# A change to a kernel

A Trainium2 kernel in Tile for eight cores. Each change is traced through the code before it is run; then its result is given, and at the end why.

## The inputs

From the reference program:

~~~python
D_MODEL = 1024
BATCH = 1
SEQ = 1024
DEPTH = 1
CHUNK = 64
D_MIX = D_MODEL
CONV_WIDTH = D_MIX // 2
CONV_GROUPS = 8
CONV_K = 3
HGRN_WIDTH = D_MIX - CONV_WIDTH
HGRN_HEADS = 4
HGRN_DK = HGRN_WIDTH // HGRN_HEADS
HGRN_DV = HGRN_WIDTH // HGRN_HEADS
N_PROJ_SLOTS = 7
PROJ_WIDTH = 3 * CONV_WIDTH + 4 * HGRN_WIDTH
MEM_LEN = 256
XATTN_HEADS = 4
XATTN_HEAD_DIM = D_MODEL // XATTN_HEADS
N_GROUPS = 4
EXPERTS_PER_GROUP = 4
N_EXPERTS = N_GROUPS * EXPERTS_PER_GROUP
TOPK_IN_GROUP = 2
D_EXPERT = D_MODEL // 2
EPS = 1e-6
kernel_name = "hymba_conv_hgrn2_xattn_hiermoe_block"
_drawn_inputs = setup_float32
def setup_float32(seed: int = 0) -> dict:
    key = jax.random.key(0)
    ks = jax.random.split(key, 24)
    f32 = jnp.float32
    def nrm(k, shape, scale):
        return jax.random.normal(k, shape, f32) * scale
    def gain(k, shape):
        return 1.0 + 0.02 * jax.random.normal(k, shape, f32)
    return {
        "x": jax.random.normal(ks[0], (BATCH, SEQ, D_MODEL), f32),
        "mem": jax.random.normal(ks[1], (BATCH, MEM_LEN, D_MODEL), f32),
        "mix_norm": gain(ks[2], (DEPTH, D_MODEL)),
        "w_in": nrm(ks[3], (DEPTH, D_MODEL, PROJ_WIDTH), D_MODEL ** -0.5),
        "conv_w": nrm(ks[4], (DEPTH, CONV_K, CONV_WIDTH), CONV_K ** -0.5),
        "hgrn_lb": jax.random.normal(ks[5], (DEPTH + 1, HGRN_WIDTH), f32),
        "hgrn_norm": gain(ks[6], (DEPTH, HGRN_WIDTH)),
        "w_out": nrm(ks[7], (DEPTH, D_MIX, D_MODEL), D_MIX ** -0.5),
        "xattn_norm": gain(ks[8], (DEPTH, D_MODEL)),
        "mem_norm": gain(ks[9], (DEPTH, D_MODEL)),
        "w_q": nrm(ks[10], (DEPTH, D_MODEL, D_MODEL), D_MODEL ** -0.5),
        "w_kv": nrm(ks[11], (DEPTH, D_MODEL, 2 * D_MODEL), D_MODEL ** -0.5),
        "w_o": nrm(ks[12], (DEPTH, D_MODEL, D_MODEL), D_MODEL ** -0.5),
        "ffn_norm": gain(ks[13], (DEPTH, D_MODEL)),
        "w_group": nrm(ks[14], (DEPTH, D_MODEL, N_GROUPS), D_MODEL ** -0.5),
        "b_group": nrm(ks[15], (DEPTH, N_GROUPS), 0.01),
        "w_expert": nrm(ks[16], (DEPTH, D_MODEL, N_EXPERTS), D_MODEL ** -0.5),
        "b_expert": nrm(ks[17], (DEPTH, N_EXPERTS), 0.01),
        "w_gate": nrm(ks[18], (DEPTH, N_EXPERTS, D_MODEL, D_EXPERT), D_MODEL ** -0.5),
        "w_up": nrm(ks[19], (DEPTH, N_EXPERTS, D_MODEL, D_EXPERT), D_MODEL ** -0.5),
        "w_down": nrm(ks[20], (DEPTH, N_EXPERTS, D_EXPERT, D_MODEL), D_EXPERT ** -0.5),
        "final_norm": gain(ks[21], (D_MODEL,)),
    }
def setup_float32(seed=0):
    import zlib
    import numpy as np
    out = dict(_drawn_inputs(seed))
    spreads = {}
    factors = {'hgrn_norm': 3.512,
     'xattn_norm': 7.599,
     'mem_norm': 8.0,
     'ffn_norm': 2.733,
     'b_group': 64.0,
     'b_expert': 24.082,
     'final_norm': 7.539}
    for name, (base, spread) in spreads.items():
        noise = np.random.default_rng([zlib.crc32(name.encode()), seed]).standard_normal(out[name].shape)
        drawn = base * np.exp(spread * noise) if base else spread * noise
        out[name] = __import__('jax').numpy.asarray(drawn.astype(out[name].dtype))
    for name, factor in factors.items():
        out[name] = (out[name] * factor).astype(out[name].dtype)
    return out
def setup_inputs():
    return {k: jnp.asarray(v).astype(jnp.bfloat16) for k, v in setup_float32(0).items()}
~~~

## The kernel

This version passes the check below. Parts that the changes do not touch are left out, as marked.

~~~python
import numpy as np
import concourse.bass as bass
from concourse import mybir
from concourse.replica_groups import get_cc_xor_peer_info
BF = mybir.dt.bfloat16
FH = mybir.dt.float16
F32 = mybir.dt.float32
ALU = mybir.AluOpType
ACT = mybir.ActivationFunctionType
AX = mybir.AxisListType
GROUP = [list(range(8))]
CORES = ("core_a", "core_b", "hbm")
EPS = 1e-6
CAP = 32
OV = 16
TAGS = {
    "t4": "memT0 memT1 h1T EA memin mf0 mf1 h1f hid sil og xs0 xs1 ys0 ys1 x1 x2",
    "t2": "ez uu ff lbt lb oml flat0 flat1 flat2 flat3 EDq EDk Xq Xk sg ccs cva wo wq wqT of lbr",
    "t1": "kk pm1 kT qT qs vv ks X1 X2 X3 qe ssend yb EL silr disp wdisp wtmp wdT hnr idf",
    "hx": "h1 h1l h2 h3 h3n cvt hidr mh00 mh01 mh10 mh11 gv vw h2T h3T pe pT yT",
    "xys": "lfh qw",
}
TAG_BUFS = {"t4": 8, "t2": 8, "t1": 10, "hx": 4, "xys": 1}
def input_shard_spec():
    return {
        "x": (None, CORES, None),
        "w_q": (None, "hbm", ("core_a", "core_b")),
        "w_o": (None, ("core_a", "core_b"), "hbm"),
        "w_gate": (None, CORES, None, None),
        "w_up": (None, CORES, None, None),
        "w_down": (None, CORES, None, None),
    }
def _decay_matrices():
    u = np.arange(128)[:, None]
    t = np.arange(128)[None, :]
    mats = []
    for blk in (128, 64, 32):
        base = (t // blk) * blk
        mid = base + blk // 2
# ... lines 40 to 49 left out
    mats.append(np.eye(128, dtype=np.float16))
# ... lines 51 to 54 left out
def _core_table():
    tab = np.zeros((8, 16), np.float32)
    for c in range(8):
        tab[c, :c] = 1.0
        if c:
            tab[c, 8 + c - 1] = 1.0
    return tab
def kernel(tc, ins, outs):
# ... lines 63 to 68 left out
    E = mybir.EngineType
    with tc.tile_pool(name="sb", bufs=1) as sb, tc.tile_pool(name="wp", bufs=7) as wp, tc.tile_pool(
        name="ps", bufs=6, space=bass.MemoryType.PSUM
    ) as psp:
# ... lines 73 to 76 left out
        def T(shape, dt, name):
            if name in tags:
                return sb.tile(shape, dt, name=name, tag=tags[name], bufs=TAG_BUFS[tags[name]])
            return sb.tile(shape, dt, name=name)
        def PS(dt=F32):
            return psp.tile([128, 512 if dt == F32 else 1024], dt, name="ps", tag="ps", bufs=6)
        def RES(name):
            return psp.tile([128, 512], F32, name=name, tag="res", bufs=2)
        blall = T([128, 8, 4], F32, "blall")
        Sall = T([128, 8, 512], FH, "Sall")
        cnall = T([128, 8, 2], F32, "cnall")
        uall = T([128, 8, 8], FH, "uall")
        Gall = [T([128, 8, 512], FH, "Gall%d" % i) for i in range(2)]
        VWall = T([128, 8, 1024], FH, "VWall")
        xrecv = [T([128, 8, 256], FH, "xrecv%d" % i) for i in range(2)]
        yrecv = [T([128, a, d], FH, "yrecv%d" % i) for i, (a, d) in enumerate(((2, 1024), (1, 1024), (1, 512), (1, 512)))]
        ov = VWall[:].rearrange("p a b -> p (a b)").bitcast(BF).rearrange("p (n r d) -> p n r d", n=4, r=8)
        DEP = mybir.DependencyInfo(mybir.DependencyClass.Sync, mybir.DependencyReason.DATA)
        chain = []
        def big(dst, src, behind=None):
            d = nc.sync.dma_start(out=dst, in_=src)
            if behind is not None:
                tc.add_manual_dep(d.ins, behind.name, DEP, reason="leave the queues to the send")
            if len(chain) >= 3:
                tc.add_manual_dep(d.ins, chain[-3].ins.name, DEP, reason="pace the weight loads")
            chain.append(d)
            return d
        V = nc.vector
        A = nc.scalar
        P = nc.gpsimd
        with tc.manual_schedule(engines={E.PE, E.Activation, E.DVE, E.Pool, E.SP}), tc.collective(
            replica_groups=GROUP,
            shared_outs=[t[:] for t in (blall, Sall, uall, *Gall, VWall, cnall, *xrecv, *yrecv)],
            sems=26,
        ) as cc:
            sb_, ss_, su_, sg0, sg1, sv_, sx0, sx1, sy0, sy1, sy2, sy3, *rest = cc.sems
            so_, sn_, sox, soy, sf_ = rest[0:4], rest[4], rest[5], rest[6:8], rest[8:]
            def last():
                t = cc.last_trigger
                return t.ins if hasattr(t, "ins") else t
            def bcast(dst, src, sem, pat="R p f -> S p R f", kind="repeat", after=None):
                cc.remote_dma_broadcast_einops(dst, src, remote_sem=sem, **{kind: pat})
                if after is not None:
                    tc.add_manual_dep(last(), after.ins.name, DEP, reason="send behind the weight loads")
                cc.wait_inc(sem, 16, acquire=[dst])
# ... lines 122 to 125 left out
            def row(i, n):
                s = ins[n][0:1, :] if len(ins[n].shape) == 2 else ins[n][:].unsqueeze(0)
                rows[i] = sb.tile([128, 1024], BF, name="row%d" % i, tag="row", bufs=3)
                nc.sync.dma_start(out=rows[i][:], in_=s.broadcast_to([128, 1024]))
# ... lines 130 to 139 left out
            W = {}
            def load_slot(nm, s):
                W[nm] = wp.tile([128, 8, 512], BF, name="w_" + nm, tag="wbig")
                for i in range(2):
                    big(W[nm][:, i * 4 : i * 4 + 4, :], win[:, i * 4 : i * 4 + 4, s * 512 : (s + 1) * 512])
# ... lines 145 to 153 left out
            wkv = wp.tile([128, 2, 8, 256], BF, name="wkv", tag="wbig")
# ... lines 155 to 163 left out
            wout = [wp.tile([128, 4, 1024], BF, name="wout%d" % i, tag="wbig") for i in range(2)]
# ... lines 165 to 174 left out
            one = epsb[:, 1:2]
            pm1 = T([1, 2, 128], BF, "pm1")
            V.memset(pm1[:, 0, :], 1.0)
            V.memset(pm1[:, 1, :], -1.0)
            Amat = T([128, 4, 128], FH, "Amat")
            V.memset(Amat[:], 0.0)
            zero = Amat[:].rearrange("p h t -> p (h t)")
            iot = T([128, CAP, 16], FH, "iot")
            P.iota(iot[:], pattern=[[1, CAP], [0, 16]], base=-1000, channel_multiplier=0, allow_small_or_imprecise_dtypes=True)
            ident_bf = T([128, 128], BF, "ident_bf")
            P.tensor_copy(ident_bf[:], ident)
            junk = T([128, 1024], BF, "junk")
            ones = T([128, 128], FH, "ones")
            P.memset(ones[:], 1.0)
            idf = T([128, 128], F32, "idf")
            P.tensor_copy(idf[:], ident)
            MM = nc.tensor.matmul
            def warm(p, n):
                for _ in range(n):
                    MM(p[:], lhsT=zero[:, 0:128], rhs=zero, start=True, stop=True)
            def spread(p, i, o=0, sign=0, start=True, stop=True):
                MM(p[:], lhsT=pm1[:, sign, :], rhs=flat[i][:, o : o + 512], start=start, stop=stop)
                return p
            def rstd(src, nm):
                ss = T([128, 1], F32, "ss_" + nm)
                A.activation(junk[:], src, ACT.Square, accum_out=ss[:])
                rs = T([128, 1], F32, "rs_" + nm)
                A.activation(rs[:], ss[:], ACT.Ln, scale=1.0 / 1024, bias=epsb[:, 0:1])
                A.activation(rs[:], rs[:], ACT.Exp, scale=-0.5)
                return ss, rs
            def scaled(src, rs, gi, dst, hh):
                sl = slice(hh * 512, hh * 512 + 512)
                g = gi[hh][:] if isinstance(gi, list) else rows[gi][:, sl]
                V.scalar_tensor_tensor(dst[:, sl], src[:, sl], rs[:], g, ALU.mult, ALU.mult)
            def tposes(src, n, idn=None, dt=FH):
                pt = PS(dt)
                for k in range(n):
                    nc.tensor.transpose(pt[:, k * 128 : (k + 1) * 128], src(k), ident if idn is None else idn)
                return pt
            def v4(pt, a=0, b=4):
                return pt[:, a * 128 : b * 128].rearrange("p (a b) -> p a b", b=128)
            def evac8(pt, dst, n=8):
                half = n // 2
                A.activation(dst(0, half), v4(pt, 0, half), ACT.Copy)
                V.tensor_copy(dst(half, n), v4(pt, half, n))
# ... lines 220 to 259 left out
            for i, ps in ((1, pm), (2, px)):
                rows[i] = sb.tile([128, 1024], BF, name="row%d" % i, tag="row", bufs=3)
# ... lines 262 to 265 left out
            V.tensor_scalar(irr[:, 1:2], irr[:, 0:1], 1.0 / 16, None, ALU.mult)
            def proj(nm, n=2, p=None):
                p = PS() if p is None else p
                for i in range(n):
                    for k in range(8):
                        MM(p[:], lhsT=h1T[:, i, k, :], rhs=W[nm][:, k, :],
                           start=(i == 0 and k == 0), stop=(i == n - 1 and k == 7))
                return p
            def projT(nm, p=None):
                p = PS() if p is None else p
                for a in range(4):
                    for k in range(8):
                        MM(p[:, a * 128 : a * 128 + 128], lhsT=W[nm][:, k, a * 128 : a * 128 + 128],
                           rhs=h1T[:, 0, k, :], start=(k == 0), stop=(k == 7))
                return p
            zf = proj("hf")
            ez = T([128, 512], F32, "ez")
            uu = T([128, 512], F32, "uu")
            ff = T([128, 512], F32, "ff")
            V.tensor_scalar(ez[:], zf[:], -43.0, None, ALU.max)
            A.activation(ez[:], ez[:], ACT.Exp, scale=-1.0)
            A.activation(ez[:], ez[:], ACT.Ln, bias=one)
            A.activation(ez[:], ez[:], ACT.Exp, scale=-1.0)
            zq = proj("hq")
            V.tensor_tensor(uu[:], oml[:], ez[:], ALU.mult)
            V.tensor_tensor(ff[:], uu[:], lb[:], ALU.add)
            kk = T([128, 512], FH, "kk")
            P.tensor_tensor(kk[:], oml[:], uu[:], ALU.subtract)
            ph = spread(RES("ph"), 3)
            hnr = T([128, 512], BF, "hnr")
            V.tensor_copy(hnr[:], ph[:])
            rsm = [rstd(memin[:, 0, :], "m0")[1]]
            A.activation(ff[:], ff[:], ACT.Ln)
            zv = proj("hi", 1)
            qs = T([128, 512], FH, "qs")
            V.tensor_copy(qs[:], zq[:])
            lfh = T([128, 2, 512], FH, "lfh")
            V.tensor_copy(lfh[:, 0, :], ff[:])
            V.tensor_tensor(lfh[:, 1, :], ff[:], lfh[:, 0, :], ALU.subtract)
            vv = T([128, 512], FH, "vv")
            A.activation(vv[:], zv[:], ACT.Copy)
            memT = T([128, 8, 256], FH, "memT0")
            mf = [T([128, 1024], F32, "mf%d" % a) for a in range(2)]
            mh = [T([128, 1024], FH, "mh%d0" % a) for a in range(2)]
            def mem_gain(a):
                for hh in range(2):
                    sl = slice(hh * 512, hh * 512 + 512)
                    P.tensor_tensor(mf[a][:, sl], memin[:, a, sl], rows[1][:, sl], ALU.mult)
            def mem_scale(a):
                for hh in range(2):
                    sl = slice(hh * 512, hh * 512 + 512)
                    A.activation(mh[a][:, sl], mf[a][:, sl], ACT.Copy, scale=rsm[a][:, 0:1])
            def mem_tpose(a):
                pt = tposes(lambda k: mh[a][:, k * 128 : (k + 1) * 128], 8)
                V.tensor_copy(memT[:, :, a * 128 : a * 128 + 128], v4(pt, 0, 8))
            mem_gain(0)
            EA = T([128, 4, 512], FH, "EA")
            blast = T([128, 4], F32, "blast")
            for h in range(4):
                pa = PS()
                for i in range(2):
                    MM(pa[:], lhsT=lfh[:, i, h * 128 : h * 128 + 128], rhs=cm[:, 0:512],
                       start=(i == 0), stop=(i == 1))
                V.tensor_copy(blast[:, h : h + 1], pa[:, 511:512])
                A.activation(EA[:, h, :], pa[:], ACT.Exp)
            bcast(blall[:], blast[:], sb_)
            mem_gain(1)
            pl = PS()
            for i in range(2):
                MM(pl[:], lhsT=cm[:, 640:768], rhs=lfh[:, i, :], start=(i == 0), stop=(i == 1))
            EL = T([128, 512], FH, "EL")
            A.activation(EL[:], pl[:], ACT.Exp)
            ptq = tposes(lambda k: qs[:, k * 128 : (k + 1) * 128], 4)
            ptk = tposes(lambda k: kk[:, k * 128 : (k + 1) * 128], 4)
            qT = T([128, 4, 128], FH, "qT")
            V.tensor_copy(qT[:], v4(ptq))
            kT = T([128, 4, 128], FH, "kT")
            V.tensor_copy(kT[:], v4(ptk))
            ks = T([128, 512], FH, "ks")
            V.tensor_tensor(ks[:], kk[:], EL[:], ALU.mult)
            mem_scale(0)
            pcc = projT("cc")
            pst = PS()
            for h in range(4):
                MM(pst[:, h * 128 : h * 128 + 128], lhsT=ks[:, h * 128 : h * 128 + 128],
                   rhs=vv[:, h * 128 : h * 128 + 128], start=True, stop=True)
            ssend = T([128, 512], FH, "ssend")
            V.tensor_copy(ssend[:], pst[:])
            bcast(Sall[:], ssend[:], ss_)
            X = [T([128, 4, 128], FH, "X%d" % (i + 1)) for i in range(3)]
            for lv, blk in enumerate((128, 64, 32)):
                hb = blk // 2
                e4 = EA[:, :, lv * 128 : lv * 128 + 128].rearrange("p h (b t) -> p h b t", t=blk)
                x4 = X[lv][:].rearrange("p h (b t) -> p h b t", t=blk)
                k4 = kT[:].rearrange("p h (b t) -> p h b t", t=blk)
                q4 = qT[:].rearrange("p h (b t) -> p h b t", t=blk)
                V.tensor_tensor(x4[:, :, :, 0:hb], k4[:, :, :, 0:hb], e4[:, :, :, 0:hb], ALU.mult)
                V.tensor_tensor(x4[:, :, :, hb:blk], q4[:, :, :, hb:blk], e4[:, :, :, hb:blk], ALU.mult)
            pd = PS()
            for h in range(4):
                for i in range(2):
                    MM(pd[:, h * 128 : h * 128 + 128], lhsT=lfh[:, i, h * 128 : h * 128 + 128],
                       rhs=cm[:, 512:640], start=(i == 0), stop=(i == 1))
            rsm.append(rstd(memin[:, 1, :], "m1")[1])
            EDq = T([128, 512], F32, "EDq")
            EDk = T([128, 512], F32, "EDk")
            ccs = T([128, 512], F32, "ccs")
            A.activation(ccs[:], pcc[:], ACT.Copy)
# ... lines 374 to 380 left out
            P.memset(uT[:, :, 0:2], 0.0)
            V.tensor_tensor(uT[:, :, 2:130], ccs[:].rearrange("p (a t) -> p a t", a=4),
                            pcx[:].rearrange("p (a t) -> p a t", a=4), ALU.mult)
            uh = T([128, 8], FH, "uh")
            V.tensor_copy(uh[:].rearrange("p (a t) -> p a t", a=4), uT[:, :, 128:130])
            bcast(uall[:], uh[:], su_)
            pcw = PS(BF)
            nc.tensor.transpose(pcw[:, 0:12], cwr[:], ident_bf[0:12, 0:12])
            cw = T([128, 12], F32, "cw")
            V.tensor_copy(cw[:], pcw[:, 0:12])
            wqT = T([128, 2, 4, 128], BF, "wqT")
            ptw = PS(BF)
            for et in range(2):
                for dtile in range(4):
                    i = et * 4 + dtile
                    nc.tensor.transpose(ptw[:, i * 128 : i * 128 + 128], wq[:, dtile, et * 128 : et * 128 + 128], ident_bf[:])
            A.activation(wqT[:].rearrange("p a b c -> p (a b c)"), ptw[:], ACT.Copy)
            kvT = T([128, 2, 2, 256], FH, "kvT")
            def kvproj(i):
                p = PS()
                nlo = 1
                for et in range(2):
                    for lo in range(nlo):
                        for k in range(8):
                            MM(p[:, et * 256 : et * 256 + 256], lhsT=wkv[:, i, k, et * 128 : et * 128 + 128],
                               rhs=memT[:, k, :], start=(lo == 0 and k == 0), stop=(lo == nlo - 1 and k == 7))
                hi = kvT[:, i].rearrange("p a b -> p (a b)")
                A.activation(hi, p[:], ACT.Copy)
            kvproj(0)
            Xq = T([128, 4, 128], F32, "Xq")
            Xk = T([128, 4, 128], F32, "Xk")
            P.tensor_tensor(Xk[:], kT[:], EDk[:].rearrange("p (h t) -> p h t", h=4), ALU.mult)
            V.tensor_tensor(Xq[:], qT[:], EDq[:].rearrange("p (h t) -> p h t", h=4), ALU.mult)
            qe = T([128, 4, 128], FH, "qe")
            V.tensor_tensor(qe[:], qT[:], EA[:, :, 384:512], ALU.mult)
            wj = T([128, 8, 4], F32, "wj")
            bm = T([128, 8, 4], F32, "bm")
            wjh = T([128, 7, 4], FH, "wjh")
            mskb = msk[:, 0:8].unsqueeze(2).to_broadcast([128, 8, 4])
            P.tensor_tensor(bm[:], blall[:], mskb, ALU.mult)
            P.memset(wj[:], 0.0)
            for j in range(5, -1, -1):
# ... lines 423 to 466 left out
            zg = proj("hg", 1, RES("zg"))
            sg = T([128, 512], F32, "sg")
            V.tensor_scalar(sg[:], zg[:], -43.0, None, ALU.max)
            A.activation(sg[:], sg[:], ACT.Exp, scale=-1.0)
            A.activation(sg[:], sg[:], ACT.Ln, bias=one)
            A.activation(sg[:], sg[:], ACT.Exp, scale=-1.0)
            gv = T([128, 1024], FH, "gv")
            for g in range(2):
                p = PS()
                for i in range(2):
                    dtile = g * 2 + i
                    for j in range(2):
                        et = j % 2
                        MM(p[:, i * 256 : i * 256 + 256], lhsT=wqT[:, et, dtile, :],
                           rhs=kvT[:, 0, et, :], start=(j == 0), stop=(j == 1))
                if g:
                    V.tensor_copy(gv[:, g * 512 : g * 512 + 512], p[:])
                else:
                    A.activation(gv[:, g * 512 : g * 512 + 512], p[:], ACT.Copy)
            for g in range(2):
                bcast(Gall[g][:], gv[:, g * 512 : g * 512 + 512], (sg0, sg1)[g], after=wlast if g == 0 else None)
            V.tensor_tensor(sg[:], sg[:], hnr[:], ALU.mult)
            V.tensor_tensor(sg[:], zg[:], sg[:], ALU.mult)
            po = PS()
            for h in range(4):
                hs = slice(h * 128, h * 128 + 128)
                MM(po[:, hs], lhsT=Amat[:, h, :], rhs=vv[:, hs], start=True, stop=False)
                for j in range(7):
                    MM(po[:, hs], lhsT=qw[:, j, h, :], rhs=Sall[:, j, hs], start=False, stop=(j == 6))
            oss = T([128, 4], F32, "oss")
            ors = T([128, 4], F32, "ors")
            yb = T([128, 512], FH, "yb")
            for h in range(4):
                hs = slice(h * 128, h * 128 + 128)
                A.activation(junk[:, hs], po[:, hs], ACT.Square, accum_out=oss[:, h : h + 1])
            A.activation(ors[:], oss[:], ACT.Ln, scale=1.0 / 128, bias=epsb[:, 0:1])
            A.activation(ors[:], ors[:], ACT.Exp, scale=-0.5)
            pcb = projT("cb")
            vw = T([128, 1024], FH, "vw")
            for mt in range(2):
                p = PS()
                for et in range(2):
                    MM(p[:], lhsT=kvT[:, 1, et, mt * 128 : mt * 128 + 128], rhs=wo[:, et, :],
                       start=(et == 0), stop=(et == 1))
                A.activation(vw[:, mt * 512 : mt * 512 + 512], p[:], ACT.Copy)
            bcast(VWall[:], vw[:], sv_)
            vtrig = last()
            utmp = T([128, 8, 8], F32, "utmp")
            V.tensor_tensor(utmp[:], uall[:], msk[:, 8:16].unsqueeze(2).to_broadcast([128, 8, 8]), ALU.mult)
            usel = T([128, 8], F32, "usel")
            V.tensor_reduce(usel[:], utmp[:].rearrange("p j c -> p c j"), AX.X, ALU.add)
# ... lines 518 to 538 left out
            def load_expert(e, which, behind=None):
                for t, n, p in ((wg, "w_gate", 8), (wu, "w_up", 8), (wd, "w_down", 4)):
                    if n not in which:
                        continue
                    t.append(wp.tile([128, p, 4096 // p], BF, name="%s%d" % (n, e), tag="wbig"))
                    s = ins[n][0, e].rearrange("(k p) f -> p k f", p=128)
                    for i in range(2):
                        sl = slice(i * p // 2, (i + 1) * p // 2)
                        big(t[e][:, sl], s[:, sl], behind)
                        behind = None
            load_expert(0, ("w_gate", "w_up", "w_down"), vtrig)
            xr2 = [RES("xres%d" % n) for n in range(2)]
            PIECES = ((0, 512), (512, 512))
# ... lines 552 to 562 left out
            def square(tiles, n):
                A.activation(junk[:, n * 512 : n * 512 + 512], xr2[n][:], ACT.Square, accum_out=tiles[0][:, n : n + 1])
            def stats(tiles, order):
                ss, b0, rs = tiles
                a, b = order
                V.tensor_scalar(b0[:], ss[:, a : a + 1], 1.0 / 1024, EPS, ALU.mult, ALU.add)
                A.activation(rs[:], ss[:, b : b + 1], ACT.Ln, scale=1.0 / 1024, bias=b0[:, 0:1])
                A.activation(rs[:], rs[:], ACT.Exp, scale=-0.5)
                return rs
            def keep(nm):
                t = T([128, 1024], F32, nm)
                for n in range(2):
                    A.activation(t[:, n * 512 : n * 512 + 512], xr2[n][:], ACT.Copy)
                return t
            def restart(t):
                for n in range(2):
                    MM(xr2[n][:], lhsT=idf[:], rhs=t[:, n * 512 : n * 512 + 512], start=True, stop=False)
# ... lines 580 to 687 left out
            for kh in range(2):
                xs = T([128, 8, 256], FH, "xs%d" % kh)
                xsv = xs[:].rearrange("p s (k c) -> p s k c", k=4)
                for k in range(4):
                    p = PS()
                    kk_ = kh * 4 + k
                    MM(p[:].rearrange("p (e c) -> p e c", e=16), lhsT=h3n[:, kk_ * 128 : kk_ * 128 + 128],
                       rhs=disp[:].rearrange("p c e -> p e c"),
                       start=True, stop=True)
                    pv = p[:].rearrange("p (s c) -> p s c", s=8)
                    if k % 2:
                        V.tensor_copy(xsv[:, :, k, :], pv)
                    else:
                        A.activation(xsv[:, :, k, :], pv, ACT.Copy)
                bcast(xrecv[kh][:], xs[:], (sx0, sx1)[kh], "R p S f -> S p R f", "rearrange")
            load_expert(1, ("w_gate", "w_up", "w_down"), last())
            row(4, "final_norm")
            A.preload_act_table_set("silu_and_others")
            restart(x2)
            pw5 = PS()
            cmx = T([128, 1], F32, "cmx")
            V.tensor_reduce(cmx[:], cnall[:].rearrange("p r c -> p (r c)"), AX.X, ALU.max)
            cmi = T([128, 1], mybir.dt.int32, "cmi")
            V.tensor_copy(cmi[:], cmx[:])
            nmax = nc.values_load(cmi[0:1, 0:1], min_val=0, max_val=128)
            warm(pw5, 3)
            pr_ = T([128, 16], F32, "posr")
            d_ = T([128, 16, CAP], FH, "disp")
            wd_ = T([128, 16, CAP], FH, "wdisp")
            wt_ = T([128, 4, 128], FH, "wtmp")
            wdT_ = T([128, 4, 128], FH, "wdT")
            xy_ = T([128, 4096], FH, "qw")
            x_ = xy_[:].rearrange("p (s f) -> p s f", s=8)
            y_ = xy_[:].rearrange("p (f d) -> p f d", f=4)
            hd_ = T([128, 4, 256], FH, "hidr")
            sl_ = T([128, 256], F32, "silr")
            flat_ = [t[:].rearrange("p a b -> p (a b)") for t in Gall]
            xo_ = flat_[0][:, 0:2048].rearrange("p (r f) -> p r f", r=8)
            yo_ = flat_[1][:, 0:2048].rearrange("p (e d) -> p e d", e=2)
            xso = xy_[:, 0:2048].rearrange("p (s f) -> p s f", s=8)
            yso = xy_[:, 2048:4096].rearrange("p (e d) -> p e d", e=2)
            with tc.If(nmax > CAP):
# ... lines 730 to 732 left out
                for k in range(8):
# ... lines 734 to 736 left out
                    V.tensor_copy(xso.rearrange("p s (k c) -> p s k c", k=8)[:, :, k, :],
                                  p[:, 0 : 16 * OV].rearrange("p (s c) -> p s c", s=8))
                bcast(xo_, xso, sox, "R p S f -> S p R f", "rearrange")
            V.tensor_tensor(ex[:], ex[:], sel[:], ALU.mult)
            V.tensor_reduce(gs[:, 1:2], ex[:], AX.X, ALU.add)
# ... lines 742 to 744 left out
            V.tensor_scalar(w16[:], ex[:], gs[:, 3:4], None, ALU.mult)
            wdisp = T([128, CAP, 16], FH, "wdisp")
            V.tensor_tensor(wdisp[:], disp[:], w16[:].unsqueeze(1).to_broadcast([128, CAP, 16]), ALU.mult)
            wdT = T([128, 4, 128], FH, "wdT")
            wdv = wdisp[:].rearrange("p (h c) (r e) -> p e h r c", e=2, h=2)
            wtmp = T([128, 4, 128], FH, "wtmp")
            for i in range(4):
                V.tensor_copy(wtmp[:, i, :].rearrange("p (r c) -> p r c", r=8), wdv[:, i // 2, i % 2])
            xr = [t[:].rearrange("p r (k e c) -> p r k e c", k=4, e=2) for t in xrecv]
            hid = T([128, 2, 4, 256], FH, "hid")
            sil = T([128, 2, 512], F32, "sil")
            for e in range(2):
                ys = T([128, 2, 1024], FH, "ys%d" % e)
                for fp in range(2):
                    def gu(dst, wt, f, k):
                        MM(dst.rearrange("p (h r c) -> p h r c", h=2, r=8), lhsT=wt[e][:, k, f * 128 : f * 128 + 128],
                           rhs=xr[k // 4][:, :, k % 4, e, :].rearrange("p r (h c) -> p h r c", h=2), start=(k == 0), stop=(k == 7))
                    if e == 0 and fp == 0:
                        four = [[PS(), PS()], [PS(), PS()]]
                        for kh in range(2):
                            for f2 in range(2):
                                for i, wt in enumerate((wg, wu)):
                                    for k in range(4):
                                        gu(four[f2][i][:, 0:256], wt, f2, kh * 4 + k)
# ... lines 769 to 774 left out
                    for dst, wt in ((pg, wg), (pu, wu)):
                        for f2 in range(2):
                            for k in range(8):
                                gu(dst[:, f2 * 256 : f2 * 256 + 256], wt, fp * 2 + f2, k)
                    A.activation(sil[:, fp, :], pg[:], ACT.Silu)
                    V.tensor_tensor(hid[:, e, 2 * fp : 2 * fp + 2, :].rearrange("p a b -> p (a b)"),
                                    sil[:, fp, :], pu[:], ALU.mult)
                for ch in range(2):
                    for n in range(2):
                        p = PS()
                        for f in range(4):
                            MM(p[:], lhsT=hid[:, e, f, ch * 128 : ch * 128 + 128], rhs=wd[e][:, f, n * 512 : n * 512 + 512],
                               start=(f == 0), stop=(f == 3))
                        if e and ch:
                            o = n * 512
                            A.activation(ys[:, ch, o : o + 256], p[:, 0:256], ACT.Copy)
                            V.tensor_copy(ys[:, ch, o + 256 : o + 512], p[:, 256:512])
                            bcast(yrecv[2 + n][:], ys[:, ch : ch + 1, o : o + 512], (sy2, sy3)[n], "R (S a) f d -> S (R a) f d", "rearrange")
                        elif n:
                            V.tensor_copy(ys[:, ch, n * 512 : n * 512 + 512], p[:])
                        else:
                            A.activation(ys[:, ch, n * 512 : n * 512 + 512], p[:], ACT.Copy)
                    if e and not ch:
                        bcast(yrecv[1][:], ys[:, 0:1, :], sy1, "R (S a) f d -> S (R a) f d", "rearrange")
                if e:
                    A.preload_act_table_set("natural_log_exp_and_others")
                else:
                    bcast(yrecv[0][:], ys[:], sy0, "R (S a) f d -> S (R a) f d", "rearrange")
                    pt = tposes(lambda k: wtmp[:, k, :], 4)
                    evac8(pt, lambda a, b: wdT[:, a:b, :], n=4)
            def extra_round(r):
                A.preload_act_table_set("silu_and_others")
                V.tensor_scalar(pr_[:], pos[:], float(-(CAP * r + OV)), None, ALU.add)
                V.tensor_tensor(d_[:], pr_[:].unsqueeze(2).to_broadcast([128, 16, CAP]),
                                iot[:, :, 0].unsqueeze(1).to_broadcast([128, 16, CAP]), ALU.is_equal)
                V.tensor_tensor(wd_[:], d_[:], w16[:].unsqueeze(2).to_broadcast([128, 16, CAP]), ALU.mult)
                xf = Gall[0]
                yf = (Gall[1], Sall)[r % 2]
                xv = x_.rearrange("p s (k c) -> p s k c", k=8)
                for k in range(8):
                    p = PS()
                    MM(p[:], lhsT=h3n[:, k * 128 : k * 128 + 128], rhs=d_[:].rearrange("p e c -> p (e c)"),
                       start=True, stop=True)
                    V.tensor_copy(xv[:, :, k, :], p[:].rearrange("p (s c) -> p s c", s=8))
                bcast(xf[:], x_, sf_[2 * r - 2], "R p S f -> S p R f", "rearrange")
                wv_ = wd_[:].rearrange("p (r e) (h c) -> p e h r c", e=2, h=2)
                for i in range(4):
                    V.tensor_copy(wt_[:, i, :].rearrange("p (r c) -> p r c", r=8), wv_[:, i // 2, i % 2])
                evac8(tposes(lambda k: wt_[:, k, :], 4), lambda a, b: wdT_[:, a:b, :], n=4)
                xr_ = xf[:].rearrange("p r (k e c) -> p r k e c", k=8, e=2)
                for e in range(2):
                    for f in range(4):
                        pg = PS()
                        pu = PS()
                        for dst, wt in ((pg, wg), (pu, wu)):
                            for k in range(8):
                                MM(dst[:, 0:256].rearrange("p (h r c) -> p h r c", h=2, r=8),
                                   lhsT=wt[e][:, k, f * 128 : f * 128 + 128],
                                   rhs=xr_[:, :, k, e, :].rearrange("p r (h c) -> p h r c", h=2), start=(k == 0), stop=(k == 7))
                        A.activation(sl_[:], pg[:, 0:256], ACT.Silu)
                        V.tensor_tensor(hd_[:, f, :], sl_[:], pu[:, 0:256], ALU.mult)
                    for ch in range(2):
                        for n in range(2):
                            p = PS()
                            for f in range(4):
                                MM(p[:], lhsT=hd_[:, f, ch * 128 : ch * 128 + 128], rhs=wd[e][:, f, n * 512 : n * 512 + 512],
                                   start=(f == 0), stop=(f == 3))
                            V.tensor_copy(y_[:, 2 * e + ch, n * 512 : n * 512 + 512], p[:])
                yv = yf[:].rearrange("p a b -> p (a b)").rearrange("p (f d) -> p f d", f=4)
                bcast(yv, y_, sf_[2 * r - 1], "R (S a) f d -> S (R a) f d", "rearrange")
                for n in range(2):
                    for i in range(4):
                        MM(xr2[n][:], lhsT=wdT_[:, i, :], rhs=yv[:, i, n * 512 : n * 512 + 512], start=False, stop=False)
                A.preload_act_table_set("natural_log_exp_and_others")
            def rounds(r):
                extra_round(r)
                if CAP * (r + 1) + OV < 128:
                    with tc.If(nmax > CAP * (r + 1) + OV):
                        rounds(r + 1)
# ... lines 854 to 887 left out
            def combine(e):
                ysrc = lambda i, n: yrecv[2 + n][:, 0] if i == 3 else yrecv[i // 2][:, i % 2, n * 512 : n * 512 + 512]
                for i in (2 * e, 2 * e + 1):
                    for n in range(2):
                        MM(xr2[n][:], lhsT=wdT[:, i, :], rhs=ysrc(i, n),
                           start=False, stop=(i == 3))
# ... lines 894 to 933 left out
~~~

## The check

Each version is built for the chip and then run in the instruction-level simulator with its race detector on. The run must end, and the outputs must be finite and agree with the reference within bounds. A version can fail by a data race, a semaphore race, a deadlock, NaN or inf, wrong values, a read of memory that it has not written, or a refusal by the build. The simulator fills memory that was never written with NaN and refuses most reads of bytes that still belong to an earlier tile. Tile gives a tile its slot at its first write; tiles of one tag take their slots in the order in which the code first writes them, while other ready work may be reordered; a deadlock over slots is found when the kernel is built.

## Change 1, to the kernel above

~~~diff
--- before.py
+++ after.py
@@ -5,6 +5,7 @@
 BF = mybir.dt.bfloat16
 FH = mybir.dt.float16
 F32 = mybir.dt.float32
+FR = mybir.dt.float32r
 ALU = mybir.AluOpType
 ACT = mybir.ActivationFunctionType
 AX = mybir.AxisListType
@@ -14,13 +15,13 @@
 CAP = 32
 OV = 16
 TAGS = {
-    "t4": "memT0 memT1 h1T EA memin mf0 mf1 h1f hid sil og xs0 xs1 ys0 ys1 x1 x2",
-    "t2": "ez uu ff lbt lb oml flat0 flat1 flat2 flat3 EDq EDk Xq Xk sg ccs cva wo wq wqT of lbr",
-    "t1": "kk pm1 kT qT qs vv ks X1 X2 X3 qe ssend yb EL silr disp wdisp wtmp wdT hnr idf",
+    "t4": "memT0 wqT h1T EA memin mf0 mf1 h1f hid sil og xs0 xs1 ys0 ys1 x1 x2",
+    "t2": "ez uu ff lbt lb oml flat0 flat1 flat2 flat3 EDq EDk Xq Xk sg ccs cva wo wq of lbr",
+    "t1": "pm1 X1 X2 qe ssend yb EL silr disp wdisp wtmp wdT hnr idf",
     "hx": "h1 h1l h2 h3 h3n cvt hidr mh00 mh01 mh10 mh11 gv vw h2T h3T pe pT yT",
     "xys": "lfh qw",
 }
-TAG_BUFS = {"t4": 8, "t2": 8, "t1": 10, "hx": 4, "xys": 1}
+TAG_BUFS = {"t4": 8, "t2": 8, "t1": 9, "hx": 4, "xys": 1}
 def input_shard_spec():
     return {
         "x": (None, CORES, None),
@@ -88,7 +89,7 @@
         uall = T([128, 8, 8], FH, "uall")
         Gall = [T([128, 8, 512], FH, "Gall%d" % i) for i in range(2)]
         VWall = T([128, 8, 1024], FH, "VWall")
-        xrecv = [T([128, 8, 256], FH, "xrecv%d" % i) for i in range(2)]
+        xrecv = [Sall[:, 4 * i : 4 * i + 4, :].rearrange("p a b -> p (a b)").rearrange("p (r f) -> p r f", r=8) for i in range(2)]
         yrecv = [T([128, a, d], FH, "yrecv%d" % i) for i, (a, d) in enumerate(((2, 1024), (1, 1024), (1, 512), (1, 512)))]
         ov = VWall[:].rearrange("p a b -> p (a b)").bitcast(BF).rearrange("p (n r d) -> p n r d", n=4, r=8)
         DEP = mybir.DependencyInfo(mybir.DependencyClass.Sync, mybir.DependencyReason.DATA)
@@ -106,7 +107,7 @@
         P = nc.gpsimd
         with tc.manual_schedule(engines={E.PE, E.Activation, E.DVE, E.Pool, E.SP}), tc.collective(
             replica_groups=GROUP,
-            shared_outs=[t[:] for t in (blall, Sall, uall, *Gall, VWall, cnall, *xrecv, *yrecv)],
+            shared_outs=[t[:] for t in (blall, Sall, uall, *Gall, VWall, cnall, *yrecv)],
             sems=26,
         ) as cc:
             sb_, ss_, su_, sg0, sg1, sv_, sx0, sx1, sy0, sy1, sy2, sy3, *rest = cc.sems
@@ -176,9 +177,10 @@
             pm1 = T([1, 2, 128], BF, "pm1")
             V.memset(pm1[:, 0, :], 1.0)
             V.memset(pm1[:, 1, :], -1.0)
-            Amat = T([128, 4, 128], FH, "Amat")
-            V.memset(Amat[:], 0.0)
-            zero = Amat[:].rearrange("p h t -> p (h t)")
+            Amat = T([128, 4, 128], FR, "Amat")
+            zt = T([128, 512], FH, "zt")
+            V.memset(zt[:], 0.0)
+            zero = zt[:]
             iot = T([128, CAP, 16], FH, "iot")
             P.iota(iot[:], pattern=[[1, CAP], [0, 16]], base=-1000, channel_multiplier=0, allow_small_or_imprecise_dtypes=True)
             ident_bf = T([128, 128], BF, "ident_bf")
@@ -186,6 +188,7 @@
             junk = T([128, 1024], BF, "junk")
             ones = T([128, 128], FH, "ones")
             P.memset(ones[:], 1.0)
+            P.memset(Amat[:].bitcast(F32), 0.0)
             idf = T([128, 128], F32, "idf")
             P.tensor_copy(idf[:], ident)
             MM = nc.tensor.matmul
@@ -286,10 +289,15 @@
             A.activation(ez[:], ez[:], ACT.Exp, scale=-1.0)
             A.activation(ez[:], ez[:], ACT.Ln, bias=one)
             A.activation(ez[:], ez[:], ACT.Exp, scale=-1.0)
-            zq = proj("hq")
+            zq = PS()
+            for a in range(4):
+                for i in range(2):
+                    for k in range(8):
+                        MM(zq[:, a * 128 : a * 128 + 128], lhsT=W["hq"][:, k, a * 128 : a * 128 + 128],
+                           rhs=h1T[:, i, k, :], start=(i == 0 and k == 0), stop=(i == 1 and k == 7))
             V.tensor_tensor(uu[:], oml[:], ez[:], ALU.mult)
             V.tensor_tensor(ff[:], uu[:], lb[:], ALU.add)
-            kk = T([128, 512], FH, "kk")
+            kk = T([128, 512], F32, "kk")
             P.tensor_tensor(kk[:], oml[:], uu[:], ALU.subtract)
             ph = spread(RES("ph"), 3)
             hnr = T([128, 512], BF, "hnr")
@@ -297,12 +305,12 @@
             rsm = [rstd(memin[:, 0, :], "m0")[1]]
             A.activation(ff[:], ff[:], ACT.Ln)
             zv = proj("hi", 1)
-            qs = T([128, 512], FH, "qs")
-            V.tensor_copy(qs[:], zq[:])
+            qT = T([128, 4, 128], F32, "qT")
+            V.tensor_copy(qT[:], v4(zq))
             lfh = T([128, 2, 512], FH, "lfh")
             V.tensor_copy(lfh[:, 0, :], ff[:])
             V.tensor_tensor(lfh[:, 1, :], ff[:], lfh[:, 0, :], ALU.subtract)
-            vv = T([128, 512], FH, "vv")
+            vv = T([128, 512], FR, "vv")
             A.activation(vv[:], zv[:], ACT.Copy)
             memT = T([128, 8, 256], FH, "memT0")
             mf = [T([128, 1024], F32, "mf%d" % a) for a in range(2)]
@@ -320,6 +328,7 @@
                 V.tensor_copy(memT[:, :, a * 128 : a * 128 + 128], v4(pt, 0, 8))
             mem_gain(0)
             EA = T([128, 4, 512], FH, "EA")
+            EA2 = T([128, 4, 128], F32, "EA2")
             blast = T([128, 4], F32, "blast")
             for h in range(4):
                 pa = PS()
@@ -328,6 +337,7 @@
                        start=(i == 0), stop=(i == 1))
                 V.tensor_copy(blast[:, h : h + 1], pa[:, 511:512])
                 A.activation(EA[:, h, :], pa[:], ACT.Exp)
+                A.activation(EA2[:, h, :], pa[:, 256:384], ACT.Exp)
             bcast(blall[:], blast[:], sb_)
             mem_gain(1)
             pl = PS()
@@ -335,13 +345,10 @@
                 MM(pl[:], lhsT=cm[:, 640:768], rhs=lfh[:, i, :], start=(i == 0), stop=(i == 1))
             EL = T([128, 512], FH, "EL")
             A.activation(EL[:], pl[:], ACT.Exp)
-            ptq = tposes(lambda k: qs[:, k * 128 : (k + 1) * 128], 4)
-            ptk = tposes(lambda k: kk[:, k * 128 : (k + 1) * 128], 4)
-            qT = T([128, 4, 128], FH, "qT")
-            V.tensor_copy(qT[:], v4(ptq))
-            kT = T([128, 4, 128], FH, "kT")
+            ptk = tposes(lambda k: kk[:, k * 128 : (k + 1) * 128], 4, idf[:], F32)
+            kT = T([128, 4, 128], F32, "kT")
             V.tensor_copy(kT[:], v4(ptk))
-            ks = T([128, 512], FH, "ks")
+            ks = T([128, 512], FR, "ks")
             V.tensor_tensor(ks[:], kk[:], EL[:], ALU.mult)
             mem_scale(0)
             pcc = projT("cc")
@@ -352,10 +359,10 @@
             ssend = T([128, 512], FH, "ssend")
             V.tensor_copy(ssend[:], pst[:])
             bcast(Sall[:], ssend[:], ss_)
-            X = [T([128, 4, 128], FH, "X%d" % (i + 1)) for i in range(3)]
+            X = [T([128, 4, 128], F32 if i == 2 else FH, "X%d" % (i + 1)) for i in range(3)]
             for lv, blk in enumerate((128, 64, 32)):
                 hb = blk // 2
-                e4 = EA[:, :, lv * 128 : lv * 128 + 128].rearrange("p h (b t) -> p h b t", t=blk)
+                e4 = (EA2[:] if lv == 2 else EA[:, :, lv * 128 : lv * 128 + 128]).rearrange("p h (b t) -> p h b t", t=blk)
                 x4 = X[lv][:].rearrange("p h (b t) -> p h b t", t=blk)
                 k4 = kT[:].rearrange("p h (b t) -> p h b t", t=blk)
                 q4 = qT[:].rearrange("p h (b t) -> p h b t", t=blk)
@@ -388,14 +395,14 @@
             nc.tensor.transpose(pcw[:, 0:12], cwr[:], ident_bf[0:12, 0:12])
             cw = T([128, 12], F32, "cw")
             V.tensor_copy(cw[:], pcw[:, 0:12])
-            wqT = T([128, 2, 4, 128], BF, "wqT")
+            wqT = T([128, 2, 4, 128], FR, "wqT")
             ptw = PS(BF)
             for et in range(2):
                 for dtile in range(4):
                     i = et * 4 + dtile
                     nc.tensor.transpose(ptw[:, i * 128 : i * 128 + 128], wq[:, dtile, et * 128 : et * 128 + 128], ident_bf[:])
             A.activation(wqT[:].rearrange("p a b c -> p (a b c)"), ptw[:], ACT.Copy)
-            kvT = T([128, 2, 2, 256], FH, "kvT")
+            kvT = [T([128, 2, 256], FR if i == 0 else FH, "kvT%d" % i) for i in range(2)]
             def kvproj(i):
                 p = PS()
                 nlo = 1
@@ -404,7 +411,7 @@
                         for k in range(8):
                             MM(p[:, et * 256 : et * 256 + 256], lhsT=wkv[:, i, k, et * 128 : et * 128 + 128],
                                rhs=memT[:, k, :], start=(lo == 0 and k == 0), stop=(lo == nlo - 1 and k == 7))
-                hi = kvT[:, i].rearrange("p a b -> p (a b)")
+                hi = kvT[i][:].rearrange("p a b -> p (a b)")
                 A.activation(hi, p[:], ACT.Copy)
             kvproj(0)
             Xq = T([128, 4, 128], F32, "Xq")
@@ -478,7 +485,7 @@
                     for j in range(2):
                         et = j % 2
                         MM(p[:, i * 256 : i * 256 + 256], lhsT=wqT[:, et, dtile, :],
-                           rhs=kvT[:, 0, et, :], start=(j == 0), stop=(j == 1))
+                           rhs=kvT[0][:, et, :], start=(j == 0), stop=(j == 1))
                 if g:
                     V.tensor_copy(gv[:, g * 512 : g * 512 + 512], p[:])
                 else:
@@ -506,7 +513,7 @@
             for mt in range(2):
                 p = PS()
                 for et in range(2):
-                    MM(p[:], lhsT=kvT[:, 1, et, mt * 128 : mt * 128 + 128], rhs=wo[:, et, :],
+                    MM(p[:], lhsT=kvT[1][:, et, mt * 128 : mt * 128 + 128], rhs=wo[:, et, :],
                        start=(et == 0), stop=(et == 1))
                 A.activation(vw[:, mt * 512 : mt * 512 + 512], p[:], ACT.Copy)
             bcast(VWall[:], vw[:], sv_)
@@ -699,7 +706,7 @@
                         V.tensor_copy(xsv[:, :, k, :], pv)
                     else:
                         A.activation(xsv[:, :, k, :], pv, ACT.Copy)
-                bcast(xrecv[kh][:], xs[:], (sx0, sx1)[kh], "R p S f -> S p R f", "rearrange")
+                bcast(xrecv[kh], xs[:], (sx0, sx1)[kh], "R p S f -> S p R f", "rearrange")
             load_expert(1, ("w_gate", "w_up", "w_down"), last())
             row(4, "final_norm")
             A.preload_act_table_set("silu_and_others")
@@ -750,7 +757,7 @@
             wtmp = T([128, 4, 128], FH, "wtmp")
             for i in range(4):
                 V.tensor_copy(wtmp[:, i, :].rearrange("p (r c) -> p r c", r=8), wdv[:, i // 2, i % 2])
-            xr = [t[:].rearrange("p r (k e c) -> p r k e c", k=4, e=2) for t in xrecv]
+            xr = [t.rearrange("p r (k e c) -> p r k e c", k=4, e=2) for t in xrecv]
             hid = T([128, 2, 4, 256], FH, "hid")
             sil = T([128, 2, 512], F32, "sil")
             for e in range(2):
~~~

### Trace

1. The hunks, in order.
- `FR = float32r` is added.
- `TAGS`: `wqT` moves from t2 to t4 and `memT1` goes. `kk kT qT qs vv ks X3` leave t1, so they become untagged. t1 `bufs` goes from 10 to 9.
- `xrecv` becomes two views of `Sall`, 4 rows each, and leaves `shared_outs`.
- `Amat` becomes FR; `zt` is the new zero source; a Pool memset clears `Amat` through a float32 view.
- `zq` is computed transposed; `qs` and `ptq` go; `kk`, `qT`, `kT` become F32.
- `vv`, `ks`, `wqT` become FR. `EA2` and `X[2]` are F32.
- `kvT` becomes two tiles, the first FR.
- The uses of `xrecv` drop `[:]`.

2. The view sizes. `Sall[:, 4*i:4*i+4, :]` is 4×512 = 2048 elements, split as r=8, f=256. View 0 covers rows 0-3 and view 1 rows 4-7, which are disjoint. The later `"p r (k e c) -> p r k e c", k=4, e=2` gives c=32 = CAP. `bcast` takes an AP for `dst`, which the view is. `Sall` is still in `shared_outs`, so the target is still shared; `xo_` is likewise a part of a listed tile.

3. Can a peer's `xs` land in this core's `Sall` while `po` still reads it? The printed reads of `Sall` are `rhs=Sall[:, j, hs]`, j 0 to 6 for h 0 to 3. After them on PE come `pcb` and then the `vw` matmuls; the Trainium skill's TensorE page says matmuls start and complete in program order. ScalarE copies those results into `vw`, and `bcast(VWall[:], vw[:], sv_)` sends after that. A peer acquires `VWall` on 16 increments, uses it to form the attention result, and only from that come `h3n`, the dispatch and `xs`. So each peer's send follows this core's last `po` read. The attention lines themselves are left out, but the data path from VW to the expert input is the block's own order. This closes.

4. Can the later use of `Sall` as `yf` overwrite `xr`? For r=1, `yf = (Gall[1], Sall)[1]` is `Sall`. A peer sends `y_` only after it has acquired `xf` from all cores. This core's `xf` send follows PE matmuls into `p` inside `extra_round`, which PE runs after the `gu` reads of `xr`, provided the call of `rounds` stands after the expert loop. The function is defined after that loop, so no call can precede it. r=2 uses `Gall[1]`. No overlap remains.

5. Is the transposed query right? For each a of 4, i of 2, k of 8: stationary `W["hq"][:, k, a*128:...]`, moving `h1T[:, i, k, :]`. First trip: start at i=0, k=0; last: stop at i=1, k=7. Output is head column by token. The old form summed the same two i parts and transposed later. Each group opens with `start`, clearing the bank's bits, but the preceding group of 16 is finished by then, so its data stands. `qT` takes `v4(zq)` as [128,4,128]. Values match, with less rounding.

6. `ptk`: `tposes(..., 4, idf[:], F32)` takes `PS(F32)`, 512 columns, written at 0, 128, 256, 384. Input, identity and output are all float32. `idf` is written by `P.tensor_copy(idf[:], ident)` before this point. Legal.

7. Level-2 factors. `EA2[:, h, :]` is exp of `pa[:, 256:384]`, the lv=2 slice the old code used, and every h is written before the X loop. The two writes to X[2], 0:16 and 16:32 of each block of 32, cover all 128 columns. A consumer using one tile for both operands sees float32 on both sides; the score lines are left out.

8. Matmul pairs with FR. `pst`: `ks` FR with `vv` FR. `po`: `Amat` FR with `vv` FR, then `qw` with `Sall`, both FH, in the same PSUM group; accumulation is float32, so mixing instructions is sound. `gv`: `wqT` FR with `kvT[0]` FR. `vw` keeps FH with BF. M is 128 everywhere, so zero regions are unchanged. Producers: `vv`, `wqT`, `kvT[0]` by ScalarE, `ks` by VectorE, each writing FR.

9. `Amat`: does something write it before it is read? `P.memset(Amat[:].bitcast(F32), 0.0)` clears all 512 elements; the lines filling the blocks are left out and write the FR tile. The memset writes as float32, not float32r; zero has the same bits either way. Whether a build check wants every producer of an FR operand to be FR-typed is not settled by the Trainium skill. This one stays open.

10. `warm` uses `zero = zt[:]`, [128,512] FH, set by `V.memset(zt[:], 0.0)`, the place where the old memset stood. Covered.

11. Tag t1, nine slots. First writes among printed members: pm1, idf, hnr, EL, ssend, X1, X2, qe, yb: exactly nine, none needing a release. By `disp` EL, X1, X2 and ssend have had their readers. Does long-lived `idf` (read in `restart(x2)`) block a rotation? In the passing code ten slots held pm1, idf, kk, hnr, qs, vv, EL, qT, kT, ks before ssend and X1, and `idf` outlived both; so slots must come from whichever is free. Late live set: wdT, d_, wd_, wt_, wdT_, sl_, six. No cycle appears.

12. Tag t4, eight slots. Up to `wqT` at most h1f, h1T, memin, mf0, mf1, memT0, EA, wqT: eight names. `wqT` is 1024×4 = 4096 bytes, the size of `mf`. Its last read is the `gv` matmuls, ahead of the `hid` and `xs` tiles. t2 only loses a member.

13. Space. Added: kk, qT, kT, vv, ks, EA2, X3 at 2 KiB = 14; zt 1, Amat +1, kvT +1. Removed: t1 1, xrecv 8. The net is about +8 KiB per partition. Printed tiles come near 200 KiB before left-out ones, so a full total cannot be formed; a refusal for space is possible but not shown.

14. `kvT` indices: `kvT[i][:]` flattened is 512, written in `kvproj(i)`; reads `kvT[0][:, et, :]` and `kvT[1][:, et, mt*128:...]` agree with [128,2,256]. Good.

15. Weighing. No race, cycle or numeric fault follows from the printed lines; precision rises. What remains is a build refusal, by the untyped zero of `Amat` or by space. The riskiest new access is the remote write of `xs` into `Sall`, closed by `bcast(VWall[:], vw[:], sv_)` behind `po` on PE. The forecast is a pass, with a refusal as the next likeliest.

Verdict before the run: it passes the check (chance of passing: 66 in 100).

### Result

The version was refused by the build.

~~~text
ValueError: Not enough space for pool "wp" with 56 kb per partition, max_allocated=0 in MemoryType.SB. There was 48 kb per partition left
Pool allocated at kernel.py:84
~~~

## Trying a fix

Step 13 names it: its net growth of 8 KiB per partition is the message's gap, 56 kb for the seven 8 KiB `wbig` slots of `wp` against 48 kb left. A repair must free 8 KiB; four short-lived 2 KiB tiles can share the `t2` slots that `wqT` relieved.

~~~diff
--- before.py
+++ after.py
@@ -17,5 +17,5 @@
 TAGS = {
     "t4": "memT0 wqT h1T EA memin mf0 mf1 h1f hid sil og xs0 xs1 ys0 ys1 x1 x2",
-    "t2": "ez uu ff lbt lb oml flat0 flat1 flat2 flat3 EDq EDk Xq Xk sg ccs cva wo wq of lbr",
+    "t2": "ez uu ff lbt lb oml flat0 flat1 flat2 flat3 EDq EDk Xq Xk sg ccs cva wo wq of lbr kk ks EA2 X3",
     "t1": "pm1 X1 X2 qe ssend yb EL silr disp wdisp wtmp wdT hnr idf",
     "hx": "h1 h1l h2 h3 h3n cvt hidr mh00 mh01 mh10 mh11 gv vw h2T h3T pe pT yT",
~~~

Four private 2 KiB tiles go and `t2` keeps eight slots, so the total returns to the passing kernel's. `kk` comes when `ez` and `lb` are finished; `ks` and `EA2` end before `EDq`, and `X3` likely ends before `wqT` once did. No count above eight is visible. What weighs against it is a fault the refusal hid: the float32 memset of the float32r `Amat`, left-out uses, or `Sall` as receive target. Chance of passing: 70 in 100.

The patched version passed the check.

The run confirms that moving `kk`, `ks`, `EA2` and `X3` into `t2` frees enough space and shows no second fault; the patched version was not run on a chip. The patch cures the fault and keeps the change. `wqT` relieved one slot, not several, so the four tiles take turns with other members. A first write may now wait for an earlier member's last use. The end of `X3` was a guess at left-out lines.

## Why change 1 failed

A pool gets, for each of its tags, `bufs` times the tag's slot size, and that must fit in what the other allocations leave; the message shows this for `wp`. A tag costs the same however many tiles take turns in it, while an untagged tile with a name of its own adds its full size, times its `bufs`. Before the change `kk`, `qT`, `kT`, `vv`, `ks` and `X3` took turns in the 1 KiB slots of `t1`, and that protected the fit.

On a chip. The build refuses this version, so no program exists and nothing reaches a chip.

The trace in hindsight. Step 13 went wrong. It counted correctly, "The net is about +8 KiB per partition", but put the printed tiles "near 200 KiB", which is too low for the changed version, and then stopped at "a full total cannot be formed". It was assumed that a refusal needs a full total; a lower bound is enough.

After the change the printed large tiles, with `wp` counted in full, add up to 206.5 KiB. `cm` is read to column 768 in a matmul with the FH tile `lfh`, so 1.5 KiB more at two bytes a column makes 208, before `uT`, `utmp`, `wj` and the other small tiles. The SBUF page of the Trainium skill gives about 208 KiB usable, so the sum was already at the limit.

Step 15 named space as a possible refusal but ranked it below a pass. The other refusal, left open in step 9, does not occur: the patched version still has `P.memset(Amat[:].bitcast(F32), 0.0)`, and it passed. The `Sall` reuse of step 3 also stands in that version.

To carry over. When a change adds to SBUF, as by taking tiles out of a shared tag or by widening them, add the net growth to a lower bound of the SBUF tiles printed before the change, small ones included and every tag at `bufs` times its slot size. If that sum, taken over pools that are open together and whose tiles do not share bytes by `offset=`, exceeds about 208 KiB per partition, forecast a refusal even where some tiles are left out.
